# Retiming of the dilated-attention segments against the projection stream

A Trainium2 kernel in Tile, reviewed for correctness before it was run.

## The reference

~~~python
import jax
import jax.numpy as jnp
from jax import lax
import numpy as np
D_MODEL = 1024
BATCH = 1
SEQ = 512
DEPTH = 1
HEAD_DIM = 64
ROPE_THETA = 10000.0
RMS_EPS = 1e-6
Q_BLOCK = 128
A_HEADS = 8
A_KV_HEADS = 2
IDX_HEADS = 4
IDX_DIM = 64
TOPK_MAX = 256
B_PATTERNS = ((128, 1), (512, 4), (2048, 16))
B_N_GROUPS = 3
B_HEADS = 8
MEM_LEN = 256
M_HEADS = 4
M_HEAD_DIM = 128
BRANCH_WIDTH = 512
N_BRANCHES = 3
MOE_GROUPS = 4
EXPERTS_PER_GROUP = 4
N_EXPERTS = 16
MOE_TOPK = 2
EXPERT_HIDDEN = 512
IN_SPLITS = (512, 128, 128, 256, 64, 4, 1536, 1536, 1536, 512)
IN_WIDTH = 6212
kernel_name = 'hybrid_dsa_dilated_memory_hmoe'
def rmsnorm(x, g):
    xf = x.astype(jnp.float32)
    y = xf * lax.rsqrt(jnp.mean(xf * xf, axis=-1, keepdims=True) + RMS_EPS)
    return (y * g.astype(jnp.float32)).astype(x.dtype)
def rope(x):
    s, dh = x.shape[1], x.shape[-1]
    half = dh // 2
    inv = ROPE_THETA ** (-jnp.arange(half, dtype=jnp.float32) / half)
    ang = jnp.arange(s, dtype=jnp.float32)[:, None] * inv[None, :]
    cos = jnp.cos(ang)[None, :, None, :]
    sin = jnp.sin(ang)[None, :, None, :]
    xf = x.astype(jnp.float32)
    x1, x2 = xf[..., :half], xf[..., half:]
    return jnp.concatenate([x1 * cos - x2 * sin, x2 * cos + x1 * sin], axis=-1).astype(x.dtype)
def split_cols(a, sizes):
    out, off = [], 0
    for n in sizes:
        out.append(a[..., off:off + n])
        off += n
    return out
def sweep_query_blocks(fn, seq_len):
    out = lax.map(fn, jnp.arange(seq_len // Q_BLOCK))
    nb, b = out.shape[0], out.shape[1]
    return jnp.moveaxis(out, 0, 1).reshape(b, nb * Q_BLOCK, *out.shape[3:])
def dsa_attention(q, k, v, q_idx, k_idx, w_idx):
    b, s, h, dh = q.shape
    kvh = k.shape[2]
    g = h // kvh
    topk = min(TOPK_MAX, s // 4)
    key_pos = jnp.arange(s)
    local = jnp.arange(Q_BLOCK)
    k_idx_f = k_idx.astype(jnp.float32)
    def block(i):
        q0 = i * Q_BLOCK
        qpos = q0 + local
        qi = lax.dynamic_slice_in_dim(q_idx, q0, Q_BLOCK, axis=1).astype(jnp.float32)
        wi = lax.dynamic_slice_in_dim(w_idx, q0, Q_BLOCK, axis=1).astype(jnp.float32)
        dots = jnp.einsum('bqhd,bsd->bqhs', qi, k_idx_f) * (IDX_DIM ** -0.5)
        score = jnp.einsum('bqhs,bqh->bqs', jax.nn.relu(dots), wi) * (IDX_HEADS ** -0.5)
        causal = key_pos[None, :] <= qpos[:, None]
        score = jnp.where(causal[None], score, -jnp.inf)
        _, sel = lax.top_k(score, topk)
        valid = sel <= qpos[None, :, None]
        ks = jax.vmap(lambda kk, ii: kk[ii])(k, sel)
        vs = jax.vmap(lambda vv, ii: vv[ii])(v, sel)
        qb = lax.dynamic_slice_in_dim(q, q0, Q_BLOCK, axis=1).reshape(b, Q_BLOCK, kvh, g, dh)
        logits = jnp.einsum('bqkgd,bqjkd->bqkgj', qb, ks).astype(jnp.float32) * (dh ** -0.5)
        logits = jnp.where(valid[:, :, None, None, :], logits, -jnp.inf)
        p = jax.nn.softmax(logits, axis=-1)
        o = jnp.einsum('bqkgj,bqjkd->bqkgd', p.astype(vs.dtype), vs)
        return o.reshape(b, Q_BLOCK, h * dh)
    return sweep_query_blocks(block, s)
def dilated_attention(q, k, v):
    b, s, ng, h, dh = q.shape
    local = jnp.arange(Q_BLOCK)
    qs = [q[:, :, gi] for gi in range(ng)]
    kp = [jnp.pad(k[:, :, gi], ((0, 0), (w, 0), (0, 0), (0, 0))) for gi, (w, _) in enumerate(B_PATTERNS)]
    vp = [jnp.pad(v[:, :, gi], ((0, 0), (w, 0), (0, 0), (0, 0))) for gi, (w, _) in enumerate(B_PATTERNS)]
    def block(i):
        q0 = i * Q_BLOCK
        outs, lses = [], []
        for gi, (window, dil) in enumerate(B_PATTERNS):
            steps = jnp.arange(window // dil + 1)
            back = local[:, None] - steps[None, :] * dil
            valid = (q0 + back) >= 0
            rel = window + back
            ks = lax.dynamic_slice_in_dim(kp[gi], q0, window + Q_BLOCK, axis=1)[:, rel]
            vs = lax.dynamic_slice_in_dim(vp[gi], q0, window + Q_BLOCK, axis=1)[:, rel]
            qg = lax.dynamic_slice_in_dim(qs[gi], q0, Q_BLOCK, axis=1)
            logits = jnp.einsum('bqhd,bqjhd->bqhj', qg, ks).astype(jnp.float32) * (dh ** -0.5)
            logits = jnp.where(valid[None, :, None, :], logits, -jnp.inf)
            lse = jax.nn.logsumexp(logits, axis=-1)
            p = jnp.exp(logits - lse[..., None])
            outs.append(jnp.einsum('bqhj,bqjhd->bqhd', p.astype(vs.dtype), vs))
            lses.append(lse)
        alpha = jax.nn.softmax(jnp.stack(lses, axis=2), axis=2)
        o = jnp.einsum('bqgh,bqghd->bqhd', alpha.astype(outs[0].dtype), jnp.stack(outs, axis=2))
        return o.reshape(b, Q_BLOCK, h * dh)
    return sweep_query_blocks(block, s)
def memory_attention(qm, mem_n, w_mem_kv):
    b, m, _ = mem_n.shape
    km, vm = split_cols(mem_n @ w_mem_kv, (M_HEADS * M_HEAD_DIM, M_HEADS * M_HEAD_DIM))
    km = km.reshape(b, m, M_HEADS, M_HEAD_DIM)
    vm = vm.reshape(b, m, M_HEADS, M_HEAD_DIM)
    logits = jnp.einsum('bshd,bmhd->bhsm', qm, km).astype(jnp.float32) * (M_HEAD_DIM ** -0.5)
    p = jax.nn.softmax(logits, axis=-1)
    o = jnp.einsum('bhsm,bmhd->bshd', p.astype(vm.dtype), vm)
    return o.reshape(b, qm.shape[1], M_HEADS * M_HEAD_DIM)
def hier_moe(xn, w_group, b_group, w_sub, b_sub, w1, w3, w2):
    b, s, d = xn.shape
    t = xn.reshape(b * s, d)
    gl = (t @ w_group).astype(jnp.float32) + b_group.astype(jnp.float32)
    gp = jax.nn.softmax(gl, axis=-1)
    g_w, g_sel = lax.top_k(gp, 1)
    sl = jnp.einsum('td,gde->tge', t, w_sub).astype(jnp.float32) + b_sub.astype(jnp.float32)
    sl = jnp.take_along_axis(sl, g_sel[:, :, None], axis=1)[:, 0]
    sp = jax.nn.softmax(sl, axis=-1)
    top_p, top_e = lax.top_k(sp, MOE_TOPK)
    top_p = top_p / jnp.sum(top_p, axis=-1, keepdims=True)
    expert_id = g_sel * EXPERTS_PER_GROUP + top_e
    combine = jnp.einsum('tk,tke->te', g_w * top_p, jax.nn.one_hot(expert_id, N_EXPERTS, dtype=jnp.float32))
    out = jnp.zeros((b * s, d), jnp.float32)
    for e in range(N_EXPERTS):
        hid = jax.nn.silu(t @ w1[e]) * (t @ w3[e])
        out = out + combine[:, e:e + 1] * (hid @ w2[e]).astype(jnp.float32)
    return out.astype(xn.dtype).reshape(b, s, d)
def setup_inputs(seed: int = 0) -> dict:
    key = jax.random.key(seed)
    ks = jax.random.split(key, 19)
    f32 = jnp.float32
    L, D = DEPTH, D_MODEL
    def dense(k, shape, fan_in):
        return jax.random.normal(k, shape, f32) * (fan_in ** -0.5)
    def gain(k, shape):
        return 1.0 + 0.02 * jax.random.normal(k, shape, f32)
    def small(k, shape, scale):
        return scale * jax.random.normal(k, shape, f32)
    return {
        'x': jax.random.normal(ks[0], (BATCH, SEQ, D), f32),
        'mem': jax.random.normal(ks[1], (BATCH, MEM_LEN, D), f32),
        'g_mix': gain(ks[2], (L, D)),
        'g_mem': gain(ks[3], (L, D)),
        'w_in': dense(ks[4], (L, D, IN_WIDTH), D),
        'w_mem_kv': dense(ks[5], (L, D, 2 * M_HEADS * M_HEAD_DIM), D),
        'w_gate': dense(ks[6], (L, D, N_BRANCHES * D), D),
        'b_gate': small(ks[7], (L, N_BRANCHES * D), 0.1),
        'w_branch': dense(ks[8], (L, N_BRANCHES, BRANCH_WIDTH, D), BRANCH_WIDTH),
        'w_out': dense(ks[9], (L, D, D), D),
        'g_ffn': gain(ks[10], (L, D)),
        'w_group': dense(ks[11], (L, D, MOE_GROUPS), D),
        'b_group': small(ks[12], (L, MOE_GROUPS), 0.01),
        'w_sub': dense(ks[13], (L, MOE_GROUPS, D, EXPERTS_PER_GROUP), D),
        'b_sub': small(ks[14], (L, MOE_GROUPS, EXPERTS_PER_GROUP), 0.01),
        'w1': dense(ks[15], (L, N_EXPERTS, D, EXPERT_HIDDEN), D),
        'w3': dense(ks[16], (L, N_EXPERTS, D, EXPERT_HIDDEN), D),
        'w2': dense(ks[17], (L, N_EXPERTS, EXPERT_HIDDEN, D), EXPERT_HIDDEN),
        'g_final': gain(ks[18], (D,)),
    }
def reference(x, mem, g_mix, g_mem, w_in, w_mem_kv, w_gate, b_gate, w_branch, w_out, g_ffn,
              w_group, b_group, w_sub, b_sub, w1, w3, w2, g_final):
    b, s, d = x.shape
    h = x
    for l in range(DEPTH):
        n = rmsnorm(h, g_mix[l])
        aq, ak, av, iq, ik, iw, bq, bk, bv, mq = split_cols(n @ w_in[l], IN_SPLITS)
        aq = rope(aq.reshape(b, s, A_HEADS, HEAD_DIM))
        ak = rope(ak.reshape(b, s, A_KV_HEADS, HEAD_DIM))
        av = av.reshape(b, s, A_KV_HEADS, HEAD_DIM)
        iq = rope(iq.reshape(b, s, IDX_HEADS, IDX_DIM))
        ik = rope(ik.reshape(b, s, 1, IDX_DIM))[:, :, 0]
        y_a = dsa_attention(aq, ak, av, iq, ik, iw)
        bq = rope(bq.reshape(b, s, B_N_GROUPS * B_HEADS, HEAD_DIM)).reshape(b, s, B_N_GROUPS, B_HEADS, HEAD_DIM)
        bk = rope(bk.reshape(b, s, B_N_GROUPS * B_HEADS, HEAD_DIM)).reshape(b, s, B_N_GROUPS, B_HEADS, HEAD_DIM)
        bv = bv.reshape(b, s, B_N_GROUPS, B_HEADS, HEAD_DIM)
        y_b = dilated_attention(bq, bk, bv)
        y_m = memory_attention(mq.reshape(b, s, M_HEADS, M_HEAD_DIM), rmsnorm(mem, g_mem[l]), w_mem_kv[l])
        gates = jax.nn.sigmoid((n @ w_gate[l] + b_gate[l]).astype(jnp.float32)).astype(n.dtype)
        gates = gates.reshape(b, s, N_BRANCHES, d)
        merged = (gates[:, :, 0] * (y_a @ w_branch[l, 0])
                  + gates[:, :, 1] * (y_b @ w_branch[l, 1])
                  + gates[:, :, 2] * (y_m @ w_branch[l, 2]))
        h = h + merged @ w_out[l]
        h = h + hier_moe(rmsnorm(h, g_ffn[l]), w_group[l], b_group[l], w_sub[l], b_sub[l], w1[l], w3[l], w2[l])
    return rmsnorm(h, g_final)
_drawn_inputs = setup_inputs
def setup_inputs(seed=0):
    import zlib
    import numpy as np
    out = dict(_drawn_inputs(seed))
    spreads = {}
    factors = {'g_mix': 2.938,
     'g_mem': 4.732,
     'b_gate': 6.849,
     'b_group': 21.567,
     'b_sub': 33.441,
     'g_final': 8.466,
     'g_ffn': 8.0}
    for name, (base, spread) in spreads.items():
        noise = np.random.default_rng([zlib.crc32(name.encode()), seed]).standard_normal(out[name].shape)
        drawn = base * np.exp(spread * noise) if base else spread * noise
        out[name] = jnp.asarray(drawn.astype(out[name].dtype))
    for name, factor in factors.items():
        out[name] = (out[name] * factor).astype(out[name].dtype)
    return out
~~~

## The kernel before

This version passed the check below.

Parts that the change does not touch are left out, as marked.

~~~python
from contextlib import ExitStack
import concourse.bass as bass
import concourse.tile as tile
from concourse import mybir
from concourse._compat import with_exitstack
F32 = mybir.dt.float32
F32R = mybir.dt.float32r
BF16 = mybir.dt.bfloat16
I32 = mybir.dt.int32
U32 = mybir.dt.uint32
AF = mybir.ActivationFunctionType
OP = mybir.AluOpType
AX = mybir.AxisListType
NEG = -1.0e30
OFF = {"aq": 0, "ak": 512, "av": 640, "iq": 768, "ik": 1024, "iw": 1088,
       "bq": 1092, "bk": 2628, "bv": 4164, "mq": 5700}
JOBS = [("D0", 0), ("D12", 0), ("D12", 1), ("A", 0), ("D12", 2), ("A", 1), ("D12", 3), ("D0", 1)]
NAV = 4
AVC = 388
BR_ORDER = (0, 2, 1)
MEM_ORDER = [("k", 0), ("q", 0), ("k", 1), ("q", 1), ("k", 2), ("v", 0), ("q", 2), ("k", 3), ("q", 3), ("v", 1)]
def job_combos(kind, j):
# ... lines 23 to 25 left out
def unit_list():
    L = []
# ... lines 28 to 73 left out
class Weights:
# ... lines 75 to 82 left out
    def _dma(self):
# ... lines 84 to 87 left out
        else:
            t = self.raw_pool.tile([128, 1024], F32, name="wraw", tag="wraw", bufs=self.raw_bufs)
# ... lines 90 to 92 left out
    def _split(self):
# ... lines 94 to 98 left out
        else:
            hi = self.hl_pool.tile([128, 1024], F32R, name="whi", tag="whi", bufs=WB)
            lo = self.hl_pool.tile([128, 1024], F32R, name="wlo", tag="wlo", bufs=WB)
# ... lines 102 to 127 left out
NE = 16
CAP = 96
NO = 10
WB = 3
EWA = 3
MRAW = 14
HRAW = 8
WARM0 = (24, 6, 6)
WARMR = (10, 0)
TA = (0, 15, 22, 28)
TB = (17, 23)
NG = NE - 2
ROW = 1024 + 17
PACE0, PACE1 = 28, 40
PACE = (3, 5)
SYNC = mybir.DependencyInfo(mybir.DependencyClass.Sync, mybir.DependencyReason.DATA)
RT = [(0, 0, 1, 4), (1, 0, 3, 6), (2, 0, 8, 11), (0, 1, 10, 13), (3, 0, 13, 16), (1, 1, 17, 20), (2, 1, 25, 26), (3, 1, 31, 31)]
POOL_W = range(14, 46)
KC = {"U": 0, "iota": 128, "iog": 256, "gffn": 272, "p": 280}
NKC = 284
class ExpertWeights:
# ... lines 149 to 157 left out
    def loads(self, upto=None):
        while self.nd < min(len(self.src), upto or len(self.src)):
# ... lines 160 to 166 left out
            if self.nd >= PACE0:
                self.tc.add_manual_dep(ins.ins, self.ins[self.nd - PACE[self.nd >= PACE1]].name, SYNC, reason="pace")
            self.raw[self.nd] = t
            self.nd += 1
    def split_tile(self, raw, i=0):
        if i % 4 < 3:
            hi = self.hl_pool.tile([128, 1024], F32R, name="whi", tag="whi", bufs=WB)
            lo = self.hl_pool.tile([128, 1024], F32R, name="wlo", tag="wlo", bufs=WB)
        else:
            hi, lo = (self.more.tile([128, 1024], F32R, name=n, tag=n, bufs=1) for n in ("xhi", "xlo"))
# ... lines 177 to 193 left out
def hybrid_kernel(ctx, tc, A, out):
    nc = tc.nc
    PS = bass.MemoryType.PSUM
    cst = ctx.enter_context(tc.tile_pool(name="cst", bufs=1))
    wp = ctx.enter_context(tc.tile_pool(name="wp", bufs=1))
    yp = ctx.enter_context(tc.tile_pool(name="yp", bufs=1))
    dr = ctx.enter_context(tc.tile_pool(name="dr", bufs=1, space=bass.MemoryType.DRAM))
    p1 = ctx.enter_context(ExitStack())
    ntp = p1.enter_context(tc.tile_pool(name="ntp", bufs=1))
    c1 = p1.enter_context(tc.tile_pool(name="c1", bufs=1))
    rp = p1.enter_context(tc.tile_pool(name="rp", bufs=1))
    ps = p1.enter_context(tc.tile_pool(name="ps", bufs=1, space=PS))
    att = p1.enter_context(ExitStack())
    ap_ = att.enter_context(tc.tile_pool(name="att", bufs=1))
# ... lines 208 to 213 left out
    W = Weights(tc, wp, wp, nc.gpsimd, 2)
# ... lines 215 to 225 left out
    xts = [yp.tile([128, 2, 1024], F32, name="xt", tag=t) for t in ("b0", "b1")]
    xt = lambda i: xts[i // 2][:, i % 2]
    ident = cst.tile([128, 128], F32, name="ident")
    grow = yp.tile([1, 1024], F32, name="grow", tag="ya")
    wst = yp.tile([128, 2, 1024], F32, name="wst", tag="ym")
    for i in range(2):
        W.raw_at[2 + i] = lambda i=i: wst[:, i]
        W.where[2 + i] = lambda: [ap_.tile([128, 1024], F32R, name="ws", tag="q2", bufs=4) for _ in range(2)]
# ... lines 234 to 243 left out
    cosT = c1.tile([128, 512], F32, name="cosT")
    sinT = c1.tile([128, 512], F32, name="sinT")
    masks = c1.tile([128, 384], F32, name="masks")
    gmask, pmask = masks[:, 0:256], masks[:, 128:384]
    bgate = c1.tile([128, 24], F32, name="bgate")
    gmem = cst.tile([128, 8], F32, name="gmem")
# ... lines 250 to 252 left out
    mhalf = cst.tile([128, 1], F32, name="mhalf")
    nc.vector.memset(mhalf, -0.5)
    oneb = cst.tile([128, 128], BF16, name="oneb")
    nc.vector.memset(oneb, 1.0)
    def warm(n, pool, tag, bufs, after=()):
        with ExitStack() as st:
            for ins in after:
                st.enter_context(tc.issue_after(ins.ins))
            t = pool.tile([128, 512], F32, name="warm", tag=tag, bufs=bufs)
# ... lines 262 to 264 left out
    nTh = ntp.tile([128, 8, 512], F32R, name="nTh")
    nTl = ntp.tile([128, 8, 512], F32R, name="nTl")
# ... lines 267 to 271 left out
    one1 = rp.tile([1, 128], F32, name="one1", tag="rt", bufs=4)
    nc.vector.memset(one1, 1.0)
    gmix = []
    for h in range(2):
        gmix.append(ps.tile([128, 512], F32, name="S", tag="S", bufs=2))
# ... lines 277 to 279 left out
    def stat_x(i):
        rsx[i] = cst.tile([128, 4], F32, name="rsm", tag="rsm", bufs=3)
        scr = ap_.tile([128, 1024], F32, name="scr", tag="k2", bufs=4)
        rms(xt(i), scr, rsx[i])
    def norm_x(i):
        sm = rsx[i]
        xs = rp.tile([128, 1024], F32, name="xs", tag="st", bufs=2)
# ... lines 287 to 289 left out
        for kk in range(2):
            T = ps.tile([128, 4, 128], F32, name="T", tag="T", bufs=2)
# ... lines 292 to 297 left out
    avT = ap_.tile([128, 4, 2, 2, 64], F32R, name="avT")
    iw = cst.tile([128, 4, 4], F32, name="iw")
    V0 = yp.tile([128, 4, 4, 2, 64], F32R, name="V0", tag="yb")
    def first_proj(t):
        P = ps.tile([128, 512], F32, name="P", tag="proj", bufs=3)
# ... lines 303 to 335 left out
    def in_order(ins):
        pe = [i for i in ins if i.engine == mybir.EngineType.PE]
        for a, b in zip(pe, pe[1:]):
            tc.add_manual_dep(b, a.name, mybir.DependencyInfo(mybir.DependencyClass.NoSync,
# ... lines 340 to 342 left out
    def feed(job, fs, delay=0.0, span=0.0):
# ... lines 344 to 346 left out
        segs.sort(key=lambda s: s[:2])
    def feed_att(job, fs, delay, span):
        start = max(clk["c"] + delay, clk.get("att", 0.0))
        end = max(clk["c"] + delay + span, start + 0.8 * span)
# ... lines 351 to 362 left out
    def proj_T(evac, rhs_h=None, rhs_l=None, n=512, K=8):
# ... lines 364 to 369 left out
        P = ps.tile([128, 512], F32, name="P", tag="proj", bufs=3)
# ... lines 371 to 382 left out
    def proj_tok(lhs, ncols, evac, tiles):
# ... lines 384 to 387 left out
        for t in tiles:
            P = ps.tile([128, 512], F32, name="P", tag="proj", bufs=3)
# ... lines 390 to 403 left out
    def rope_unit(perm, then):
        t = {}
        def first():
            for i, tab in ((1, cosT), (3, sinT)):
                t[i] = rp.tile([128, 512], F32, name="t%d" % i, tag="rt", bufs=4)
                nc.vector.tensor_mul(t[i], PA, tab)
        def second():
            for i, tab in ((2, sinT), (4, cosT)):
                t[i] = rp.tile([128, 512], F32, name="t%d" % i, tag="rt", bufs=4)
                nc.vector.tensor_mul(t[i], PB, tab)
            res = []
            for (a, b, op) in ((t[1], t[2], OP.subtract), (t[3], t[4], OP.add)):
                st = rp.tile([128, 2, 512], F32R, name="st", tag="st", bufs=2)
# ... lines 417 to 427 left out
        PA = proj_T(None)
        feed("rope", [first], 1)
        PB = proj_T(None)
        feed("rope", [second], 1)
    def restack_q(sts, q2):
        for c in range(4):
            d = q2[c // 2].bitcast(F32)
            for half in range(2):
                s = sts[half].bitcast(F32)
# ... lines 437 to 447 left out
    def v_unit(perm):
        V = ap_.tile([128, 4, 4, 2, 64], F32R, name="V", tag="V", bufs=2)
        def evac(t, P):
            pv = P[:, :256].rearrange("p (c d) -> p c d", c=4)
            v = rp.tile([128, 4, 2, 64], F32R, name="vst", tag="rt", bufs=4) if perm else V[:, t]
# ... lines 453 to 461 left out
    def new_q2(job):
# ... lines 463 to 465 left out
        return ap_.tile([128, 2, 512], F32R, name="q2", tag="q2", bufs=4)
    def new_k2():
        return ap_.tile([128, 2, 512], F32R, name="k2", tag="k2", bufs=4)
    acc_d = dr.tile([512 + CAP, 1024], F32, name="acc_d")
    akst = ap_.tile([128, 2, 512], F32R, name="akst")
    aklo = ap_.tile([128, 2, 512], F32R, name="aklo")
# ... lines 472 to 480 left out
    idxw = yp.tile([128, 1152], F32, name="idxw", tag="ya")
    selb = c1.tile([128, 1152], BF16, name="selb")
    m8 = cst.tile([128, 8], F32, name="m8")
    IO = {1: 0, 2: 256, 3: 640}
    def idx_seg(i, h):
        w = 128 * (i + 1)
        def f():
            S = ps.tile([128, 512], F32, name="S", tag="S", bufs=2)
# ... lines 489 to 491 left out
            R = ap_.tile([128, 512], F32, name="R", tag="Pt", bufs=5)
# ... lines 493 to 511 left out
    st12 = cst.tile([128, 2, 4, 8], F32, name="st12")
    st0 = cst.tile([128, 2, 4, 8], F32, name="st0")
# ... lines 514 to 520 left out
    def evac_hl(T, n, tag="PT"):
        hl = ap_.tile([128, 2, 512], F32R, name="PT", tag=tag, bufs=2)
# ... lines 523 to 525 left out
    def dil_job(kind, j, q2, k2, kl, V):
# ... lines 527 to 531 left out
        D = [dict() for _ in items]
        def segA(n):
            hh, head, tp = items[n]
            def f():
                S = ps.tile([128, 512], F32, name="S", tag="S", bufs=2)
                P = ap_.tile([128, 512], F32, name="Pt", tag="Pt", bufs=5)
                D[n]["P"] = P
                for u in range(2):
# ... lines 540 to 542 left out
                    if kind == "D12":
                        for g in range(2):
                            c = 2 * hh + g
                            scores(S[:, c0 + 128 * g:c0 + 128 * g + 128], q2[c // 2], c, s,
                                   k2[c // 2][:, c % 2, s], kl[c // 2][:, c % 2, s])
                        softmax_tile(S[:, c0:c0 + 256], pmask, P[:, c0:c0 + 256],
                                     st12[:, 0, r, head:head + 1], st12[:, 1, r, head:head + 1])
                    else:
# ... lines 551 to 553 left out
                        reg = slice(c0 + 128 * lo, c0 + 256)
                        scores(S[:, reg], q2[c // 2], c, s, k2[c // 2][:, c % 2, ks], kl[c // 2][:, c % 2, ks])
                        softmax_tile(S[:, reg], gmask[:, 128 * lo:], P[:, reg],
                                     st0[:, 0, r, head:head + 1], st0[:, 1, r, head:head + 1])
            return f
        def segB(n):
            hh, head, tp = items[n]
            def f():
                T = ps.tile([128, 512], F32, name="T", tag="T", bufs=2)
# ... lines 563 to 568 left out
        def segC(n):
            hh, head, tp = items[n]
            def f():
                O = ps.tile([128, 2, 2, 128], F32, name="O", tag="O", bufs=1)
# ... lines 573 to 586 left out
                t = ap_.tile([64, 2, 128], F32, name="ot", tag="Pt", bufs=5)
# ... lines 588 to 604 left out
    def bounce_stats():
        d = dr.tile([2, 512, 8], F32, name="dst12")
        nc.sync.dma_start(d.rearrange("s (i r) h -> i s (r h)", r=4), st12.rearrange("p s r h -> p s (r h)"))
        box = ap_.tile([128, 352], F32, name="join", tag="V", bufs=2)
# ... lines 609 to 614 left out
    def betas():
# ... lines 616 to 627 left out
        e2 = ap_.tile([128, 4, 2, 2, 8], F32R, name="e2", tag="V", bufs=2)
# ... lines 629 to 631 left out
        T = ps.tile([32, 512], F32, name="T", tag="T", bufs=2)
# ... lines 633 to 635 left out
        eT = ap_.tile([32, 512], F32R, name="eT", tag="Pt", bufs=5)
        nc.scalar.copy(eT, T)
        cmb["eT"] = eT
    def pick_rows():
        pick = ap_.tile([32, 16, 64], F32R, name="pick", tag="q2", bufs=4)
# ... lines 641 to 643 left out
    def y_pair(pr):
        def f():
            B = []
            for which in range(2):
                T = ps.tile([128, 512], F32, name="T", tag="T", bufs=2)
# ... lines 649 to 657 left out
    def dsa_job(j, q2):
        D = {}
        def segA(i, pr):
            w = 128 * (i + 1)
            def f():
                l = cst.tile([128, 4], F32, name="dl", tag="dl", bufs=4)
                for u in range(2):
                    c = 2 * pr + u
                    S = ps.tile([128, 512], F32, name="S", tag="S", bufs=2)
                    P = ap_.tile([128, 512], F32, name="Pt", tag="Pt", bufs=5)
                    scores(S[:, :w], q2[c // 2], c, slice(128 * i, 128 * i + 128), akst[:, j, :w], aklo[:, j, :w])
                    mask = pmask[:, 0:128] if i == 0 else selb[:, IO[i]:IO[i] + w]
                    softmax_tile(S[:, :w], mask, P[:, :w], l[:, 2 + u:3 + u], l[:, u:u + 1])
                    D[i, c] = P
                r = cst.tile([128, 2], F32, name="dr_", tag="dr_", bufs=4)
                nc.vector.reciprocal(r, l[:, 0:2])
                for u in range(2):
                    P = D[i, 2 * pr + u]
                    nc.vector.tensor_scalar(P[:, :w], P[:, :w], r[:, u:u + 1], None, op0=OP.mult)
            return f
        def segB(i, kb):
            def f():
                T = ps.tile([128, 512], F32, name="T", tag="T", bufs=2)
# ... lines 681 to 684 left out
        def segC(i, kb):
            def f():
                if kb == 0:
                    D["O"] = ps.tile([128, 512], F32, name="O", tag="O", bufs=1)
                O = D["O"]
# ... lines 690 to 693 left out
                if kb == i:
                    t = rp.tile([64, 512], F32, name="t1", tag="rt", bufs=4)
# ... lines 696 to 714 left out
    zcol = cst.tile([128, 1], F32, name="zcol")
    nc.vector.memset(zcol, 0.0)
    ym = yp.tile([128, 4, 512], F32, name="ym")
    def mem_job(h, mq):
        D = {}
# ... lines 720 to 722 left out
        def segA(tp):
            def f():
                S = ps.tile([128, 512], F32, name="S", tag="S", bufs=2)
                P = ap_.tile([128, 512], F32, name="Pt", tag="Pt", bufs=5)
                l = cst.tile([128, 4], F32, name="dl", tag="dl", bufs=4)
# ... lines 728 to 731 left out
                    mm(S[:, reg], mq[:, 0, s], kl_, False, False)
                    mm(S[:, reg], mq[:, 1, s], kh, False, True)
                    softmax_tile(S[:, reg], zcol.to_broadcast([128, 256]), P[:, reg], l[:, 2 + u:3 + u],
                                 l[:, u:u + 1], sc)
                r = cst.tile([128, 2], F32, name="dr_", tag="dr_", bufs=4)
                nc.vector.reciprocal(r, l[:, 0:2])
                for u in range(2):
                    reg = slice(256 * u, 256 * u + 256)
                    nc.vector.tensor_scalar(P[:, reg], P[:, reg], r[:, u:u + 1], None, op0=OP.mult)
                D["P", tp] = P
            return f
        def segB(tp):
            def f():
                T = ps.tile([128, 512], F32, name="T", tag="T", bufs=2)
                for kb in range(2):
                    for u in range(2):
                        nc.tensor.transpose(T[:, 256 * kb + 128 * u:256 * kb + 128 * u + 128],
                                            D["P", tp][:, 256 * u + 128 * kb:256 * u + 128 * kb + 128], ident)
                D["T", tp] = evac_hl(T, 512)
            return f
        def segC(tp):
            def f():
                if tp == 0:
                    D["O"] = ps.tile([128, 512], F32, name="O", tag="O", bufs=1)
                O = D["O"][:, 256 * tp:256 * tp + 256]
                ph, pl = D["T", tp][:, 0], D["T", tp][:, 1]
                V = mv[h // 2]
                for kb in range(2):
                    vs = slice(128 * (h % 2), 128 * (h % 2) + 128)
                    ks = slice(256 * kb, 256 * kb + 256)
                    mm(O, V[:, kb, 0, vs], ph[:, ks], kb == 0, False)
                    mm(O, V[:, kb, 0, vs], pl[:, ks], False, False)
                    mm(O, V[:, kb, 1, vs], ph[:, ks], False, kb == 1)
                if tp == 1:
                    nc.scalar.copy(ym[:, h], D["O"])
            return f
        return [segA(0), segA(1), segB(0), segB(1), segC(0), segC(1)]
    memx = ap_.tile([128, 2, 1024], F32, name="memx", tag="V", bufs=2)
    nc.sync.dma_start(memx, A["mem"].rearrange("(t p) d -> p t d", p=128))
    memT = [yp.tile([128, 8, 256], F32R, name="memT", tag=t) for t in ("b0", "b1")]
    def mem_norm(t):
        def f():
            xm = memx[:, t]
            sm = cst.tile([128, 4], F32, name="rsm", tag="rsm", bufs=3)
            scr = ap_.tile([128, 1024], F32, name="scr", tag="k2", bufs=4)
            rms(xm, scr, sm)
            nc.vector.tensor_scalar(xm, xm, sm[:, 0:1], None, op0=OP.mult)
        return f
    def mem_tr(t, kk):
        def f():
            xm = memx[:, t]
            T = ps.tile([128, 4, 128], F32, name="T", tag="T", bufs=2)
            for u in range(4):
                nc.tensor.transpose(T[:, u], xm[:, (4 * kk + u) * 128:(4 * kk + u + 1) * 128], ident)
            for u in range(4):
                k = 4 * kk + u
                hi, lo = (memT[a][:, k, 128 * t:128 * t + 128] for a in range(2))
                nc.scalar.activation(hi, T[:, u], AF.Copy, scale=gmem[:, k:k + 1])
                nc.vector.scalar_tensor_tensor(lo, T[:, u], gmem[:, k:k + 1], hi.bitcast(F32), op0=OP.mult,
                                               op1=OP.subtract)
        return f
    def lhs_mem(t, k):
        return memT[0][:, k, 128 * t:128 * t + 128], memT[1][:, k, 128 * t:128 * t + 128]
    yt = {}
    feed("mem", [mem_norm(0), mem_norm(1)] + [mem_tr(t, kk) for t in range(2) for kk in range(2)], 3, 12)
    rope_unit(False, iq_then)
    rope_unit(False, ik_then)
    feed_att("idx", [idx_seg(i, h) for i in range(1, 4) for h in range(4)], 10, 10)
    feed("top", [topk_seg(i, r, r + 1) for i in range(1, 4) for r in range(16)], 22, 70)
    drain("mem")
    mk = [new_k2(), new_k2()]
    mv, mqs = {}, {}
    def mem_k(h):
        def ev(P):
            hi = mk[h // 2][:, 0, 256 * (h % 2):256 * (h % 2) + 256]
            lo = mk[h // 2][:, 1, 256 * (h % 2):256 * (h % 2) + 256]
            nc.scalar.copy(hi, P[:, :256])
            nc.vector.tensor_sub(lo, P[:, :256], hi.bitcast(F32))
        proj_T(ev, memT[0], memT[1], 256)
    def mem_v(j):
        V = ap_.tile([128, 2, 2, 256], F32R, name="V", tag="V", bufs=2)
        mv[j] = V
        def ev(t, P):
            nc.scalar.copy(V[:, t, 0], P[:, :256])
            nc.vector.tensor_sub(V[:, t, 1], P[:, :256], V[:, t, 0].bitcast(F32))
        proj_tok(lhs_mem, 256, ev, range(2))
    def mem_q(h):
        def ev(P):
            mq = new_q2(("M", h))
            nc.scalar.copy(mq[:, 0], P)
            nc.vector.tensor_sub(mq[:, 1], P, mq[:, 0].bitcast(F32))
            mqs[h] = mq
        proj_T(ev)
    fed = []
    for kind, h in MEM_ORDER:
        {"k": mem_k, "v": mem_v, "q": mem_q}[kind](h)
        while len(fed) < 4 and len(fed) in mqs and len(fed) // 2 in mv and (
                MEM_ORDER.index(("k", len(fed))) <= MEM_ORDER.index((kind, h))):
            feed_att(("M", len(fed)), mem_job(len(fed), mqs[len(fed)]), 3, 5)
            fed.append(len(fed))
    Oall = None
    last = ("M", 2), ("M", 3)
    for kind, j in JOBS:
        if kind == "A":
            def then(sts, j=j):
                q2 = [new_q2(("A", j)), new_q2(("A", j))]
                restack_q(sts, q2)
                if j == 0:
                    drain("top")
                    yt["a"] = yp.tile([128, 4, 512], F32, name="ya", tag="ya")
                feed_att(("A", j), dsa_job(j, q2), 13, 20)
            rope_unit(False, then)
            continue
        if Oall is None:
            drain("M")
        perm = kind == "D12"
        V = V0 if Oall is None else v_unit(perm)
        if Oall is None:
            drain(*last)
            Oall = [yp.tile([128, 4, 512], F32, name="Oall", tag=t) for t in ("b0", "b1")]
        q2, k2, kl = [], [], []
        def q_then(sts, q2=q2, job=(kind, j)):
            q2.extend([new_q2(job), new_q2(job)])
            restack_q(sts, q2)
        def k_then(sts, kind=kind, j=j, q2=q2, k2=k2, kl=kl, V=V, last=last):
            drain(*last)
            k2.extend([new_k2(), new_k2()])
            kl.extend([new_k2(), new_k2()])
            restack_k(sts, [(k2[c // 2].bitcast(F32)[:, c % 2], kl[c // 2].bitcast(F32)[:, c % 2])
                            for c in range(4)])
            feed_att((kind, j), dil_job(kind, j, q2, k2, kl, V), 7, 14)
        rope_unit(perm, q_then)
        rope_unit(perm, k_then)
        last = ((kind, j),)
    graw = {}
    yt["b"] = yp.tile([128, 4, 512], F32, name="yb", tag="yb")
    feed("cmb", [bounce_stats], 1)
    feed("cmb", [pick_rows, betas], 24, 1)
    feed("cmb", [y_pair(p) for p in range(4)], 29, 2)
    i0 = BR_ORDER[0]
    for m in range(8):
        def ev(P, m=m):
            if m < 4:
                t = rp.tile([128, 512], F32, name="t1", tag="rt", bufs=4)
            elif m % 2 == 0:
                graw["st"] = rp.tile([128, 2, 512], F32, name="st", tag="st", bufs=2)
                t = graw["st"][:, 0]
            else:
                t = graw["st"][:, 1]
            nc.scalar.activation(t, P, AF.Identity, bias=bgate[:, 8 * i0 + m:8 * i0 + m + 1])
            graw[m] = t
        proj_T(ev)
    drain_all()
    in_order(traced[first_traced:])
    att.close()
    gp = p1.enter_context(tc.tile_pool(name="gp", bufs=1, reuse_waits="tile"))
    macc = gp.tile([128, 8, 512], F32, name="macc")
    ysrc = {0: yt["a"], 1: yt["b"], 2: ym}
    def split_y(src):
        y = gp.tile([128, 2, 4, 512], F32R, name="yhl", tag="yhl", bufs=1)
        for c in range(4):
            nc.scalar.copy(y[:, 0, c], src[:, c])
            nc.vector.tensor_sub(y[:, 1, c], src[:, c], y[:, 0, c].bitcast(F32))
        return y
    def branch(y, m, hi, lo):
        P = ps.tile([128, 512], F32, name="B", tag="S", bufs=2)
        hv = hi.rearrange("p (m k c) -> p m k c", m=2, k=4)[:, m % 2]
        lv = lo.rearrange("p (m k c) -> p m k c", m=2, k=4)[:, m % 2]
        for k in range(4):
            mm(P, hv[:, k], y[:, 0, k], k == 0, False)
            mm(P, hv[:, k], y[:, 1, k], False, False)
            mm(P, lv[:, k], y[:, 0, k], False, k == 3)
        return P
    y0 = split_y(ysrc[i0])
    for m in range(8):
        nc.scalar.activation(graw[m], graw[m], AF.Sigmoid)
    for m in range(8):
        if m % 2 == 0:
            g = next_gran()
            hi, lo = W.get(g)
        P = branch(y0, m, hi, lo)
        if m % 2 == 0:
            W.splits(g + 2)
        else:
            W.splits(g + 3)
        nc.vector.tensor_mul(macc[:, m], P, graw[m])
    mg = []
    for i in BR_ORDER[1:]:
        y = split_y(ysrc[i])
        gt = {}
        for m in range(8):
            def ev(P, m=m):
                gt[m] = rp.tile([128, 512], F32, name="t1", tag="rt", bufs=4)
                nc.scalar.activation(gt[m], P, AF.Sigmoid, bias=bgate[:, 8 * i + m:8 * i + m + 1])
            proj_T(ev)
            if m % 2 == 1:
                g = next_gran()
                hi, lo = W.get(g)
                for mm_ in (m - 1, m):
                    P = branch(y, mm_, hi, lo)
                    W.splits(g + 2 if mm_ == m - 1 else g + 3)
                    nc.vector.tensor_mul(gt[mm_], P, gt[mm_])
                    nc.vector.tensor_add(macc[:, mm_], macc[:, mm_], gt[mm_])
                    if i == BR_ORDER[-1]:
                        if not mg:
                            mg = [yp.tile([128, 2, 8, 128], F32R, name="mg", tag=t) for t in ("ya", "yb", "b0", "b1")]
                        for t in range(4):
                            a = macc[:, mm_, 128 * t:128 * t + 128]
                            nc.scalar.copy(mg[t][:, 0, mm_], a)
                            nc.vector.tensor_sub(mg[t][:, 1, mm_], a, mg[t][:, 0, mm_].bitcast(F32))
    p1.close()
    mo = ctx.enter_context(tc.tile_pool(name="mo", bufs=1, reuse_waits="tile"))
    ma = ctx.enter_context(tc.tile_pool(name="ma", bufs=1, reuse_waits="tile"))
    mb = ctx.enter_context(tc.tile_pool(name="mb", bufs=1, reuse_waits="tile"))
    ps = ctx.enter_context(tc.tile_pool(name="ps2", bufs=1, space=PS, reuse_waits="tile"))
    def mraw(shape=(128, 1024), dt=F32):
        return ma.tile(list(shape), dt, name="mraw", tag="mraw", bufs=MRAW)
    def hraw():
        return mb.tile([128, 1024], F32, name="hraw", tag="hraw", bufs=HRAW)
    def wraw():
        return wp.tile([128, 1024], F32, name="wraw", tag="wraw", bufs=2)
    def gain(name):
        return mo.tile([128, 1024], F32, name=name, tag="gain")
    def yslot(tag):
        box = {}
        def a():
            box["t"] = yp.tile([128, 2, 1024], F32, name="yraw", tag=tag)
            return box["t"][:, 0]
        return [(a, tag, 2), (lambda: box["t"][:, 1], tag, 2)]
    ring = ([(hraw, "h", HRAW)] * HRAW + yslot("ym") + [(mraw, "m", MRAW)] * (MRAW - 4)
            + [s for t in ("ya", "yb", "b0", "b1") for s in yslot(t)] + [(wraw, "w", 2)] * 2
            + [(lambda: gain("graw"), "g", 1)] + [(mraw, "m", MRAW)] * 4)
    hist, slots = {}, []
    for i in range(12 * NE):
        new, tag, b = ring[i % len(ring)]
        h = hist.setdefault(tag, [])
        before = h[-b] if len(h) >= b else None
        if tag[0] in "yb" and before is not None and len(h) % 2 == 0:
            before = h[-1]
        slots.append((new, before))
        h.append(i)
    EW = ExpertWeights(tc, slots, wp, mb, nc.sync)
    for e in range(NE + 1):
        for u in ([0, 1, 2, 3] if e < NE else []) + ([4, 5] if e > 0 else []):
            r = ((e if u < 4 else e - 1) * 6 + u) * 128
            if e < NE:
                for h in range(2):
                    EW.add(A["w_exp"][r:r + 128, 1024 * h:1024 * h + 1024])
    for h in range(2):
        for u in (4, 5):
            r = ((NE - 1) * 6 + u) * 128
            EW.add(A["w_exp"][r:r + 128].rearrange("p (k n c) -> p k n c", k=2, n=2)[:, :, h])
    EW.loads(HRAW + 2)
    wo_raw = []
    for j in range(4):
        t = mraw()
        nc.sync.dma_start(t, A["w_p1"][len(ulist) - NAV - 4 + j])
        wo_raw.append(t)
    hts = [mraw() for _ in range(4)]
    def htok(t, c0=0, c1=1024):
        return hts[t][:, c0:c1]
# ... lines 993 to 997 left out
    rb = mo.tile([128, 24], F32, name="rb")
    nc.sync.dma_start(rb, A["b_router"].partition_broadcast(128))
    rw = mo.tile([128, 8, 24], F32, name="rw")
    nc.sync.dma_start(rw, A["w_router"])
    kc = mo.tile([128, NKC], F32, name="kc")
# ... lines 1003 to 1007 left out
    onef = mo.tile([128, 128], F32, name="onef")
    nc.vector.memset(onef, 1.0)
    Rs = mo.tile([128, 4, 24], F32, name="Rs")
    box = []
    def router_part(t, kk):
        T = ps.tile([128, 4, 128], F32, name="T", tag="T", bufs=2)
        for u in range(4):
            tr = nc.tensor.transpose(T[:, u], htok(t, 512 * kk + 128 * u, 512 * kk + 128 * u + 128), ident)
        hT = mo.tile([128, 4, 128], F32, name="xrT", tag="hT", bufs=1)
# ... lines 1017 to 1022 left out
        D = {}
        def part(u):
            def f():
                if u == 0:
                    D["R"] = ps.tile([128, 512], F32, name="A", tag="A", bufs=4)
                R = D["R"]
# ... lines 1029 to 1035 left out
    accs = [ps.tile([128, 512], F32, name="A", tag="A", bufs=4) for _ in range(4)]
# ... lines 1037 to 1046 left out
    def wol(j):
        if j < 2:
            return wp.tile([128, 1024], F32R, name="wol", tag="wraw", bufs=2)
        if j == 2:
            return mo.tile([128, 1024], F32R, name="wol", tag="xT", bufs=1)
        return mb.tile([128, 1024], F32R, name="wol", tag="xlo", bufs=1)
    for j in range(4):
        hi = wp.tile([128, 1024], F32R, name="wo", tag="whi" if j % 2 == 0 else "wlo", bufs=WB)
# ... lines 1055 to 1061 left out
    xn_d = dr.tile([512, ROW], F32, name="xn_d")
    E12 = mo.tile([128, 4, 2, 16], F32, name="E12")
    Af = mo.tile([128, 4, 16], F32, name="Af")
    Cs = mo.tile([128, 4, 16], F32, name="Cs")
    wts = mo.tile([128, 4, 2], F32, name="wts")
    pos = mo.tile([128, 4, 2], F32, name="pos")
    X = ps.tile([128, 512], F32, name="A", tag="A", bufs=4)
    def route(t, rstd):
        L = mo.tile([128, 24], F32, name="lg", tag="lg", bufs=2)
        L2 = mo.tile([128, 16], F32, name="lg2", tag="lg2", bufs=2)
        s = mo.tile([128, 13], F32, name="rs", tag="rs", bufs=2)
        g8 = mo.tile([128, 8], F32, name="g8", tag="g8", bufs=2)
        s8 = mo.tile([128, 8], F32, name="s8", tag="s8", bufs=2)
        gi = mo.tile([128, 8], U32, name="gi", tag="gi", bufs=2)
        si = mo.tile([128, 8], U32, name="si", tag="si", bufs=2)
        jk = mo.tile([128, 16], F32, name="jk", tag="jk", bufs=2)
        V = mo.tile([128, 2, 16], F32, name="vb", tag="vb", bufs=2)
# ... lines 1079 to 1087 left out
        C = ps.tile([128, 512], F32, name="A", tag="A", bufs=4)
# ... lines 1089 to 1094 left out
        if t:
            p = mo.tile([128, 16], F32, name="Ap", tag="Ap", bufs=2)
# ... lines 1097 to 1100 left out
        def rest():
# ... lines 1102 to 1109 left out
            ohp = mo.tile([128, 2, CAP], F32, name="ohp", tag="ohp", bufs=2)
# ... lines 1111 to 1123 left out
    ct = [mo.tile([128, 17], F32, name="ct%d" % t) for t in range(4)]
    def select(t, e):
        st = mo.tile([128, CAP], F32, name="selt", tag="selt", bufs=4)
# ... lines 1127 to 1129 left out
    def xrow():
        return mo.tile([128, ROW], F32, name="xg", tag="xg")
    half = {}
    def tail_a(t):
        half[t] = sm = mo.tile([128, 4], F32, name="lsm", tag="lsm", bufs=2)
        scr = mo.tile([128, 512], F32, name="scr", tag="hg", bufs=1)
        nc.scalar.activation(scr, htok(t, 0, 512), AF.Square, accum_out=sm[:, 1:2])
        nc.vector.tensor_scalar(sm[:, 1:2], sm[:, 1:2], 1.0 / 1024, 1e-6, op0=OP.mult, op1=OP.add)
    def tail_b(t):
        sm = half[t]
        xn = xrow()[:, 0:1024] if t % 2 == 0 else mo.tile([128, 1024], F32, name="xn", tag="yo")
        scr = mo.tile([128, 512], F32, name="scr", tag="hg", bufs=1)
# ... lines 1142 to 1162 left out
    for t in range(4):
        P = ps.tile([128, 512], F32, name="Y", tag="Y", bufs=2)
# ... lines 1165 to 1173 left out
    X0 = [ps.tile([CAP, 512], F32, name="Y", tag="Y", bufs=2) for _ in range(2)]
# ... lines 1175 to 1190 left out
    xT = mo.tile([128, 2, 8, CAP], F32R, name="xT", tag="xT", bufs=1)
# ... lines 1192 to 1196 left out
    for kk in range(2):
        T = ps.tile([128, 4, CAP], F32, name="T", tag="T", bufs=2)
# ... lines 1199 to 1207 left out
    idf = mo.tile([CAP, 16], F32, name="idf")
    idx = mo.tile([CAP, 16], I32, name="idx")
    EW.behind = [nc.vector.tensor_copy(idx, X[:CAP, 0:16]), nc.scalar.copy(idf, X[:CAP, 0:16])]
    tiny = mo.tile([128, 1], F32, name="tiny")
# ... lines 1212 to 1218 left out
    def scales(src):
        sc = mo.tile([CAP, 17], F32, name="sc", tag="sc", bufs=3)
        nc.gpsimd.tensor_copy(sc[:, 0:src.shape[1]], src)
        return sc
    def split_x(xg):
        xT = mo.tile([128, 2, 8, CAP], F32R, name="xT", tag="xT", bufs=1)
        for kk in range(2):
            T = ps.tile([128, 4, CAP], F32, name="T", tag="T", bufs=2)
# ... lines 1227 to 1233 left out
    def up(xT):
        P = ps.tile([CAP, 512], F32, name="A", tag="A", bufs=4)
# ... lines 1236 to 1242 left out
    def hidden(P1, P3, r):
        g = mo.tile([CAP, 512], F32, name="hg", tag="hg", bufs=1)
# ... lines 1245 to 1248 left out
    def split_h(g):
        T = ps.tile([128, 4, CAP], F32, name="T", tag="T", bufs=2)
        for u in range(4):
            nc.tensor.transpose(T[:, u], g[:, 128 * u:128 * u + 128], ident[:CAP, :CAP])
        hT = mo.tile([128, 2, 4, CAP], F32R, name="hT", tag="hT", bufs=1)
        hT_ins[:] = [nc.scalar.copy(hT[:, 0], T), nc.vector.tensor_sub(hT[:, 1], T, hT[:, 0].bitcast(F32))]
        return hT
    def down(hT, mid=None):
        P = [ps.tile([CAP, 512], F32, name="Y", tag="Y", bufs=2) for _ in range(2)]
# ... lines 1258 to 1268 left out
    def add_rows(P, w, ix):
        y = mo.tile([CAP, 1024], F32, name="yo", tag="yo")
# ... lines 1271 to 1280 left out
    def counts():
        N = ps.tile([128, 512], F32, name="A", tag="A", bufs=4)
        mm(N[:, :16], onef, before[3], True, True)
        p5 = mo.tile([CAP, 1], F32, name="p5")
        sf = mo.tile([CAP, 16], F32, name="sf")
        sidx = mo.tile([CAP, 16], I32, name="sidx")
# ... lines 1287 to 1291 left out
        ov = mo.tile([128, 4, 16], F32, name="ov")
# ... lines 1293 to 1295 left out
        nf = mo.tile([128, 1], F32, name="nf")
        nc.vector.tensor_reduce(out=nf, in_=ov[:, 0], op=OP.add, axis=AX.X)
        novi = mo.tile([1, 1], I32, name="novi")
        nc.vector.tensor_copy(novi, nf[0:1])
        acc.update(ov=ov, novi=novi, sidx=sidx, p5=p5)
    def last_select(e):
        sel = mo.tile([CAP, 4, 128], F32R, name="sel%d" % e)
        T = ps.tile([CAP, 4, 128], F32, name="T", tag="T", bufs=2)
# ... lines 1304 to 1319 left out
    for e in range(NE):
        P1 = up(xT)
        if e == 0:
            C0 = ps.tile([128, 512], F32, name="A", tag="A", bufs=4)
# ... lines 1324 to 1326 left out
            sc[0] = mo.tile([CAP, 17], F32, name="sc", tag="sc", bufs=3)
# ... lines 1328 to 1365 left out
    sms = [mo.tile([128, 4], F32, name="fsm%d" % t) for t in range(4)]
    os_ = [mraw() for t in range(4)]
    Z, lastz = {}, []
    def combine(t, nh, le):
        if le == 0:
            z = zt[4 * nh + t]
            Z[t, nh] = ps.tile([128, 512], F32, name=z, tag=z, bufs=4 if z == "A" else 2)
        for hl in range(2):
            lastz[:] = [mm(Z[t, nh], acc[NG + le][:, t], yl[le][nh][:, hl], le + hl == 0, le + hl == NE - NG)]
    def final_half(t, nh):
        h = htok(t, 512 * nh, 512 * nh + 512)
        nc.vector.tensor_add(h, h, Z[t, nh])
        sq = mo.tile([128, 512], F32, name="sq", tag="hg", bufs=1)
# ... lines 1379 to 1390 left out
    for nh in range(2):
        P = ps.tile([CAP, 512], F32, name="A", tag="A", bufs=4)
# ... lines 1393 to 1417 left out
    with tc.If(nov > 0):
# ... lines 1419 to 1466 left out
        X = ps.tile([128, 512], F32, name="A", tag="A", bufs=4)
        for c in range(8):
            ohp = mo.tile([128, 2, CAP], F32, name="ohp", tag="ohp", bufs=2)
# ... lines 1470 to 1478 left out
        for j in range(NO):
# ... lines 1480 to 1486 left out
            def wget():
                n = st["n"]
                st["n"] += 1
                raw = wp.tile([128, 1024], F32, name="orw", tag="wraw", bufs=2)
# ... lines 1491 to 1497 left out
        for t in range(4):
            nc.sync.dma_start(htok(t), acc_d[128 * t:128 * t + 128])
            sm = cst.tile([128, 4], F32, name="rsm", tag="rsm", bufs=3)
# ... lines 1501 to 1504 left out
def host_arrays(inp):
# ... lines 1506 to 1512 left out
    H = {}
    L = unit_list()
    P = np.empty((len(L) - NAV, 128, 1024), np.float32)
# ... lines 1516 to 1543 left out
    E = np.empty((16, 6, 128, 2048), np.float32)
# ... lines 1545 to 1571 left out
    H["c_cos"] = np.tile(np.cos(ang).T.astype(np.float32), (4, 1))
    H["c_sin"] = np.tile(np.sin(ang).T.astype(np.float32), (4, 1))
# ... lines 1574 to 1581 left out
_INS = ["w_p1", "w_av", "x", "mem", "g_mix", "g_mem", "b_gate", "w_exp", "w_router", "b_router", "g_ffn", "g_final",
        "c_cos", "c_sin", "c_ident", "c_masks", "c_moe"]
def kernel(**inputs):
# ... lines 1585 to 1587 left out
    H = host_arrays(inputs)
    arrays, A = {}, {}
    for name in _INS:
        a = H[name]
        arrays[f"in_{name}_dram"] = a
        A[name] = nc.dram_tensor(f"in_{name}_dram", a.shape, mybir.dt.from_np(a.dtype), kind="ExternalInput").ap()
    out = nc.dram_tensor("out_0_dram", (1, 512, 1024), F32, kind="ExternalOutput").ap()
# ... lines 1595 to 1599 left out
~~~

## The change

The kernel traces attention work as small segments placed among the projection matmuls by a software clock, so that TensorE always has projection work while softmax and evacuation run elsewhere. The change starts each dilated-attention job later after its keys are restacked, at delay 12 instead of 7, and spreads its segments over 12 units instead of 14. The later start should let the rope and hi/lo splits finish before score matmuls reach the in-order PE stream. The arithmetic is unchanged.

~~~diff
--- before.py
+++ after.py
@@ -858,9 +858,9 @@
             k2.extend([new_k2(), new_k2()])
             kl.extend([new_k2(), new_k2()])
             restack_k(sts, [(k2[c // 2].bitcast(F32)[:, c % 2], kl[c // 2].bitcast(F32)[:, c % 2])
                             for c in range(4)])
-            feed_att((kind, j), dil_job(kind, j, q2, k2, kl, V), 7, 14)
+            feed_att((kind, j), dil_job(kind, j, q2, k2, kl, V), 12, 12)
         rope_unit(perm, q_then)
         rope_unit(perm, k_then)
         last = ((kind, j),)
     graw = {}
~~~

## The check

The check is the build for the chip, then a run in the instruction-level simulator with its race detector on. The run must end, and the outputs must be finite and agree with the reference within bounds. The ways it can end:

A. it passes
B. a data race: two accesses to the same memory (SBUF, PSUM or DRAM) that nothing orders, a PSUM bank conflict among them
C. a semaphore race: a wait that different increments can meet, or an increment or clear that is not ordered with a wait and can change what the wait sees
D. deadlock or hang: instructions wait on each other for ever, whether the build finds the cycle, the simulator stops, or the run times out
E. NaN or inf turns up in an output or on the way
F. wrong values: finite, but they differ from the reference by more than the check allows
G. a read of memory that was never written or still holds another tile's data, or an access out of bounds
H. the build refuses the kernel: no space, an operand or instruction that the hardware rules do not allow, or a check of the builder such as low-precision accumulation
I. the chip stops the program with an error

## The review, before the run

The edit changes where `dil_job` segments fall in the trace. Tile derives data dependencies from that order, and `in_order` chains every PE instruction in it. The risks are therefore a consumer traced before its producer, and a slot cycle through the PE chain.

**Jobs inside the loop.**
- `k2` has four slots and each D job takes all four. `drain(*last)` precedes the `new_k2()` calls, so the previous job is fully traced first. Safe.
- `q2` has four slots, two per job. The body of `new_q2(job)` is partly hidden, but it takes the job name, presumably to drain the old owner. Slots recycle oldest first.
- `V` has two slots. From `("D12", 2)` on, each new `V` replaces the one two D jobs back, which `drain(*last)` has already finished. Safe.
- `O` has one PSUM slot, and DSA keeps it open across segments. `start = max(clk["c"] + delay, clk.get("att", 0.0))` keeps attention jobs serial, and the drains run oldest first. No dilated `segC` should land inside an open DSA accumulation.
- `Pt` and `T` are used job by job in the same order as before.

**bounce_stats.** It is fed at delay 1, after the last rope `second`, which has the same time and was fed earlier. `second` leads to `k_then`, which drains `("D12", 3)`. So `st12` is complete, and `box` can take the slot of `V` from `("D12", 3)`. Safe.

**The last job, ("D0", 1), against betas.** This place deserves the least trust.

Let T be the clock when the loop ends. `feed("cmb", [pick_rows, betas], 24, 1)` is issued at T. The rope `second` runs no earlier than T+1, and only then does `k_then` call `feed_att`.
- Before: the job spans T+8 to T+22, ending two units ahead of `pick_rows`.
- After: it spans T+13 to T+25, so its tail overlaps `pick_rows` at T+24 and `betas` at about T+24.5.

A D0 job has four heads and four query tiles, two pairs per item. That is eight items and about 24 A/B/C segments, 0.5 apart. With `k/n` spacing the last `segC` falls at T+24.5, a tie with `betas`. The sort key is `s[:2]`, and `betas` was fed first, so it likely goes first. Any extra delay of `k_then` makes the overlap larger.

The statistics survive this: the last `segA` is several segments earlier, so `st0` is written. The slots do not. `e2` in `betas` uses `tag="V", bufs=2`. The two slots then hold `box` and the `V` of `("D0", 1)`. `box` is 352 columns wide, apparently the join plus scratch, so it is probably still read while `e2` is written. `e2` therefore needs the `V` slot, whose last readers are the final `segC` matmuls.

The transposes of `e2` into the `[32, 512]` tile `T` would come before those matmuls on PE, and `in_order` fixes that order. The cycle would be: `segC` matmul after `e2` transpose, transpose after `e2` write, write after `V` release, release after `segC` matmul. The slot allocator would find this at build time.

What would close the suspicion is hidden: a drain of `("D0", 1)` at the top of `betas`, or a coarser segment list. Ten grouped segments would end at T+23.8 and pass. No visible line supplies a drain.

**y_pair** at T+29 still follows every D0 segment, so `Oall` is complete. `pick` uses a `q2` slot freed by `("D12", 3)`. Both safe.

**Other failures.** Shapes, dtypes, matmul flags and engine choices are untouched. Races and numerics should be as before, because Tile places the semaphores and no consumer is seen to move ahead of its producer.

Chances: A 0.37, B 0.01, C 0.01, D 0.55, E 0.01, F 0.01, G 0.02, H 0.02, I 0.00.

Forecast: D

## The result

The version deadlocked.

~~~text
DeadlockException: Deadlock detected!
Tile yraw_6489 (needed by I-6490, InstDMACopy from kernel.py::165) is waiting for a slot of tag 'ym' of pool 'yp' (bufs=1); all of that tag's slots are held by ym_400.
Tile whi_5356 (needed by I-5358, InstTensorCopy from kernel.py::112) is waiting for a slot of tag 'whi' (without tag= or offset=, a tile's tag is its name) of pool 'wp' (bufs=3); all of that tag's slots are held by whi_5100, whi_5203, whi_5316.
Tile e2_5291 (needed by I-5292, InstTensorCopy from kernel.py::630) is waiting for a slot of tag 'V' of pool 'att' (bufs=2); all of that tag's slots are held by V_4253, join_4880.
Tile wraw_5360 (needed by I-5361, InstDMACopy from kernel.py::90) is waiting for a slot of tag 'wraw' (without tag= or offset=, a tile's tag is its name) of pool 'wp' (bufs=2); all of that tag's slots are held by wraw_5207, wraw_5320.
If the tiles on a line above must be live at the same time, raise bufs= for their tag or give some of them another tag.
  line 1595, in kernel: with tile.TileContext(nc) as tc:
~~~

## The repair

A later version passed the same check. Against the failing version:

~~~diff
--- before.py
+++ after.py
@@ -853,19 +853,19 @@
         def q_then(sts, q2=q2, job=(kind, j)):
             q2.extend([new_q2(job), new_q2(job)])
             restack_q(sts, q2)
         def k_then(sts, kind=kind, j=j, q2=q2, k2=k2, kl=kl, V=V, last=last):
             drain(*last)
             k2.extend([new_k2(), new_k2()])
             kl.extend([new_k2(), new_k2()])
             restack_k(sts, [(k2[c // 2].bitcast(F32)[:, c % 2], kl[c // 2].bitcast(F32)[:, c % 2])
                             for c in range(4)])
-            feed_att((kind, j), dil_job(kind, j, q2, k2, kl, V), 12, 12)
+            feed_att((kind, j), dil_job(kind, j, q2, k2, kl, V), 9, 12)
         rope_unit(perm, q_then)
         rope_unit(perm, k_then)
         last = ((kind, j),)
     graw = {}
     yt["b"] = yp.tile([128, 4, 512], F32, name="yb", tag="yb")
     feed("cmb", [bounce_stats], 1)
     feed("cmb", [pick_rows, betas], 24, 1)
     feed("cmb", [y_pair(p) for p in range(4)], 29, 2)
     i0 = BR_ORDER[0]
~~~

## Why

**The tiles, in code order.** Three tiles of tag `"V"` in pool `att` matter, and that tag has `bufs=2`.
- The first is the `V` that `v_unit` makes for the loop's last job, `("D0", 1)`. No visible line makes another `V` after it, and the next tile of the tag is the one named `join`. It is therefore `V_4253`.
- The second is `box` in `bounce_stats`, printed as `join_4880`.
- The third is `e2` in `betas`, printed as `e2_5291`.

The message says that `e2_5291` waits while `V_4253` and `join_4880` hold both slots. So `e2` can be written only after one of them is released.

**Why V is not released.** `V_4253` is the value operand of `("D0", 1)`, and its last readers are taken to be that job's `segC` matmuls, whose lines are left out. When those are traced is decided by `feed_att((kind, j), dil_job(...), 12, 12)`. When `betas` is traced is decided by `feed("cmb", [pick_rows, betas], 24, 1)`. No visible line drains `("D0", 1)` before `betas`.

Let T be the clock after the loop, and suppose `second`, which calls `k_then`, runs at T+1.

| delay, span | nominal end of the D0 job | result |
|---|---|---|
| 7, 14 | T+22 | passed |
| 12, 12 | T+25 | deadlock |
| 9, 12 | T+22 | passed |

`pick_rows` and `betas` are fed with delay 24 and span 1, so they fall from T+24 on. With 12, 12 the tail of the D0 job falls among or after them. The start is also `max(clk["c"] + delay, clk.get("att", 0.0))`, so a backlog could push the end later still.

**The cycle.** `in_order` chains the PE instructions in trace order.
1. `betas` traces the write of `e2` and then its transposes into the `[32, 512]` tile `T`.
2. At least one `segC` matmul that reads `V_4253` is traced after those transposes, so the chain puts it behind them on PE.
3. The transposes wait for the write of `e2`, and that write waits for a slot.
4. `V_4253` gives up its slot only after that `segC` matmul.

**The other lines of the message** fit as consequences. PE stops at the transposes, so projection matmuls behind them keep `whi` tiles. The splits then have no `whi` slot, and the `wraw` tiles they read stay held. `ym_400` is read by `split_y`, in code after the attention phase, so `yraw_6489` waits too.

**The repair.** Its single changed line lowers the delay from 12 to 9 and keeps the span of 12. The nominal end returns to that of the version before the change. By these nominal times the `segC` matmuls are traced ahead of `betas`, PE reaches them first, `V_4253` is released, and `e2` takes its slot.

This is a real cure for this schedule. It works by timing, however: `betas` still has no visible dependence on `("D0", 1)`, and another change of offsets can bring the cycle back. A drain of `("D0", 1)` at the head of `betas`, as `k_then` does with `drain(*last)`, would state the order, provided the job has been fed by then (not run). A third slot for tag `"V"` might also break the cycle, if there is space (not run).

**Not settled.**
- The bodies of `feed`, `feed_att` and the clock are partly left out, so the real times and the number of late segments are unknown.
- The reader that keeps `join_4880` alive is not shown. The copy that fills `e2` may read it.
- Where between 9 and 12 the delay starts to fail was not tried.

## On a chip

The build raises `DeadlockException`, so no program reaches a chip. If the same order were forced onto hardware, TensorE would be expected to wait for ever, because the transposes stand ahead of the matmuls that free their input's slot; the Trainium skill, page "TensorE: Matmul & The Clock Gate", says that matmuls keep program order. The rest is an inference from the code and the message.

## The review in hindsight

The review named the fault and chose the right letter. The deciding step was to set the new end of the job against the fixed start of `betas`, then count the tag's slots: "`e2` therefore needs the `V` slot, whose last readers are the final `segC` matmuls." It then closed the cycle through `in_order`. The message shows exactly that pair of holders, `V_4253` and `join_4880`.

One step is weaker than it reads. "After: it spans T+13 to T+25" takes the start from `clk["c"] + delay` alone. The review had itself quoted `max(clk["c"] + delay, clk.get("att", 0.0))`, and the end carries a second bound, `start + 0.8 * span`. A backlog in `clk["att"]` could move the tail further past `betas`. The "tie with `betas`" at T+24.5 also rests on a segment count from lines that are left out. The order of tail and `betas` is what matters, and that was right.

## What to carry to other kernels

When trace order is set by clock offsets and one engine is chained in that order, a change of offsets is a change of slot lifetimes. For each tag, compare the end of the last reader (the clock when it is fed, plus delay and span, with any backlog) with the start of the next tile that needs its slot: here 7+14 and 9+12 passed, while 12+12 against a fixed 24 deadlocked. If only the offsets keep the two apart, look for a drain that states the order. In a deadlock message, look first for a tile whose holder's last reader stands behind the waiter's consumer on the in-order engine; the other lines may only follow from it.
